# A change to a kernel

A Trainium2 kernel in Tile. Each change is traced through the code before it is run; then its result is given, and at the end why.

## The inputs

From the reference program:

~~~python
D_MODEL = 2048
BATCH = 1
SEQ = 256
DEPTH = 1
HEAD_DIM = 128
N_ATT_HEADS = D_MODEL // (2 * HEAD_DIM)
N_RET_HEADS = D_MODEL // (2 * HEAD_DIM)
D_ATT = N_ATT_HEADS * HEAD_DIM
D_RET = N_RET_HEADS * HEAD_DIM
D_MIX = D_ATT + D_RET
D_IN_PROJ = 3 * D_ATT + 4 * D_RET
DILATED_PATTERNS = ((128, 1), (512, 4), (2048, 16))
RET_CHUNK = 128
D_FF = -(-(8 * D_MODEL) // (3 * 256)) * 256
EPS = 1e-6
kernel_name = 'hybrid_dilated_attn_retention_block'
_drawn_inputs = setup_inputs
def setup_inputs(seed: int = 0) -> dict:
    key = jax.random.key(seed)
    ks = jax.random.split(key, 16)
    f32 = jnp.float32
    nrm = lambda k, shape, scale: jax.random.normal(k, shape, f32) * scale
    gain = lambda k, shape: 1.0 + 0.01 * jax.random.normal(k, shape, f32)
    base = np.log(-np.log(1.0 - 2.0 ** (-5.0 - np.arange(N_RET_HEADS)))).astype(np.float32)
    base = jnp.asarray(base)[None, :]
    return {
        'x': jax.random.normal(ks[0], (BATCH, SEQ, D_MODEL), f32),
        'norm_mix_w': gain(ks[1], (DEPTH, D_MODEL)),
        'w_in': nrm(ks[2], (DEPTH, D_MODEL, D_IN_PROJ), D_MODEL ** -0.5),
        'ret_decay_fwd': base + 0.05 * jax.random.normal(ks[3], (DEPTH, N_RET_HEADS), f32),
        'ret_decay_bwd': base + 0.05 * jax.random.normal(ks[4], (DEPTH, N_RET_HEADS), f32),
        'ret_norm_w': gain(ks[5], (DEPTH, D_RET)),
        'w_out': nrm(ks[6], (DEPTH, D_MIX, D_MODEL), D_MIX ** -0.5),
        'norm_ffn_w': gain(ks[7], (DEPTH, D_MODEL)),
        'w_gate': nrm(ks[8], (DEPTH, D_MODEL, D_FF), D_MODEL ** -0.5),
        'w_up': nrm(ks[9], (DEPTH, D_MODEL, D_FF), D_MODEL ** -0.5),
        'w_down': nrm(ks[10], (DEPTH, D_FF, D_MODEL), D_FF ** -0.5),
        'norm_final_w': gain(ks[11], (D_MODEL,)),
    }
def setup_inputs(seed=0):
    import zlib
    import numpy as np
    out = dict(_drawn_inputs(seed))
    spreads = {}
    factors = {'norm_mix_w': 5.845, 'ret_norm_w': 8.0, 'norm_ffn_w': 8.0, 'norm_final_w': 5.812}
    for name, (base, spread) in spreads.items():
        noise = np.random.default_rng([zlib.crc32(name.encode()), seed]).standard_normal(out[name].shape)
        drawn = base * np.exp(spread * noise) if base else spread * noise
        out[name] = __import__('jax').numpy.asarray(drawn.astype(out[name].dtype))
    for name, factor in factors.items():
        out[name] = (out[name] * factor).astype(out[name].dtype)
    return out
~~~

## The kernel

This version passes the check below.

~~~python
import math
from contextlib import ExitStack
import concourse.bass as bass
import concourse.tile as tile
from concourse import mybir
from concourse._compat import with_exitstack
from concourse.masks import make_identity
F32 = mybir.dt.float32
F32R = mybir.dt.float32r
AF = mybir.ActivationFunctionType
ALU = mybir.AluOpType
AX = mybir.AxisListType
P = 128
D = 2048
S = 256
DH = 128
NH = 8
FF = 5632
EPS = 1e-6
KT = D // P
NB = 512
SCALE = DH ** -0.5
NEG = -1e30
GROUPS = ((0, 4, 4), (4, 8, 4), (8, 11, 2))
INPUT = (((0, 0), (1, 0)), ((2, 0), (2, 1)), ((0, 1), (1, 1)), ((3, 0), (4, 0)), ((5, 0), (6, 0)), ((3, 1), (4, 1)), ((5, 1), (6, 1)))
KIND_IN = ("in0", "in1", "in", "in_c", "in_c", "in_c", "in_c")
AHEAD = 3
MAIN = "1a 5a H 2a C T 3a C 6a C 7a 1b C 4a 5b C 2b 6b C 7b M C C 3b 4b"
ORDERS = {
    "in0": "C C C C N C C C C C C C C C C C C",
    "in1": "1a 5a C 2a C 3a C H C T C T C 6a C 7a M C C 4a C C C",
    "in": "1a 5a H C 2a C T 3a C T C 6a C 7a M C C C 4a C C C C",
    "in_c": "C H C T C T C C C C C C C C C C C C C",
    "out0": "1a 5a H C 2a T C 6a 7a M C 3a C 4a C C C C C C C C",
    "out1": "1a 5a 2a C 3a C T 6a C 7a C M C 4a C T C C C C C C",
    "gu_first": "1a 5a 2a C T C C T C 3a 6a C 7a C 4a M C C C C C C",
    "main": MAIN,
    "short": "1a 5a H 2a C T 3a C 6a C 7a C M C 4a C C C",
    "final": "1a 5a 2a C 3a C 6a C 7a M C 4a K K K K Z",
}
def steps_of(kind):
    out, k = [], 4 * sum(w[0] == "1" for w in ORDERS[kind].split())
    for w in ORDERS[kind].split():
        if w in "CK":
            out.append((w, k))
            k += 1
        elif w[0].isdigit():
            out.append((int(w[0]), "ab".index(w[1])))
        else:
            out.append((w, 0))
    return out
def tiles_of(kind):
    out = []
    for what, n in steps_of(kind):
        if what in ("C", "K"):
            out.append(n)
        else:
            out += [(n, r, c) for r, c in {1: [(0, 0), (0, 1), (1, 1)], 2: [(1, 0)]}.get(what, [])]
    return out
def kinds_gu():
    out = []
    for lo, hi, _ in GROUPS:
        out.append(["gu_first" if fb == 0 else "main" for fb in range(lo, hi)])
    return out
def kinds_dn():
    return [["short", "final"] if s == 2 else ["main", "main"] for _, _, s in GROUPS]
@with_exitstack
def encoder_layer(ctx: ExitStack, tc: tile.TileContext, xT, x, gains, gain_f, decay, tab, bias, w_st, y):
    nc = tc.nc
    const = ctx.enter_context(tc.tile_pool(name="const", bufs=1))
    rawp = ctx.enter_context(tc.tile_pool(name="rawp", bufs=1))
    wsp = ctx.enter_context(tc.tile_pool(name="wsp", bufs=5))
    actp = ctx.enter_context(tc.tile_pool(name="actp", bufs=24))
    resp = ctx.enter_context(tc.tile_pool(name="resp", bufs=4))
    tmp = ctx.enter_context(tc.tile_pool(name="tmp", bufs=8))
    psm = ctx.enter_context(tc.tile_pool(name="banks", bufs=8, space=bass.MemoryType.PSUM))
    flat = "p f t -> p (f t)"
    homes = {"c": 3, "22": 3, "12": 2, "t": 1}
    def atile(name, home=None, dtype=F32R):
        if home:
            return rawp.tile([P, 2, 2, S], dtype, tag=f"raw{home}", name=name, bufs=homes[home])
        return actp.tile([P, 2, 2, S], dtype, tag="act", name=name)
    def ttile(name):
        return tmp.tile([P, 2, S], F32, tag="tmp", name=name)
    def ps1(name):
        return psm.tile([P, 2 * S], F32, tag="psm", name=name)
    def halves(ps):
        return ps.rearrange("p (i t) -> p i t", i=2)
    zero = actp.tile([P, NB], F32R, tag="act", name="zero")
    nc.gpsimd.memset(zero.bitcast(F32), 0.0)
    nw = const.tile([P, 2 * KT + NH], F32, name="nw")
    nc.scalar.dma_start(nw, gains)
    ident = const.tile([P, P], F32, name="ident")
    make_identity(nc, ident)
    mean_h = const.tile([P, 1], F32, name="mean_h")
    nc.gpsimd.memset(mean_h, 1.0 / DH)
    mhalf = const.tile([P, 4], F32, name="mhalf")
    nc.gpsimd.memset(mhalf, -0.5)
    rates = const.tile([P, 2 * NH], F32, name="rates")
    r1 = const.tile([P, 2], F32, name="r1")
    r2 = const.tile([P, 2], F32, name="r2")
    facs = const.tile([P, 2], F32, name="facs")
    sums_x, sums_h, sums_y = (const.tile([P, 2, 4], F32, name=f"sums_{n}") for n in "xhy")
    queue, later, soon, slots, stream = {}, [], [], ([], []), []
    def ch(ins):
        ins = ins.ins
        if ins.engine in queue:
            tc.add_manual_dep(
                ins, queue[ins.engine].name,
                mybir.DependencyInfo(mybir.DependencyClass.NoSync, mybir.DependencyReason.DATA), reason="stream",
            )
        queue[ins.engine] = ins
    def copy(out, src, func=AF.Copy, **kw):
        ch(nc.scalar.activation(out, src, func, **kw))
    def tt(out, x, y, op):
        ch(nc.vector.tensor_tensor(out, x, y, op=op))
    def stt(out, x, s, y, op0, op1):
        ch(nc.vector.scalar_tensor_tensor(out, x, s, y, op0=op0, op1=op1))
    def halved(to, src):
        copy(to[:, :, 0, :], src)
        tt(to[:, :, 1, :], src, to[:, :, 0, :].bitcast(F32), ALU.subtract)
    def weighed(to, src, w):
        for f in range(2):
            copy(to[:, f, 0, :], src[:, f, :], scale=w[:, f:f + 1])
            stt(to[:, f, 1, :], src[:, f, :], w[:, f:f + 1], to[:, f, 0, :].bitcast(F32), ALU.mult, ALU.subtract)
    def plus(out, other):
        if len(out.shape) == 3:
            out, other = (t.rearrange("p n c -> p (n c)") for t in (out, other))
        ch(nc.gpsimd.dma_start(out, other, accum_op=ALU.add))
    def pair_sums(t, name):
        s = ttile(f"s_{name}")
        a11, a21, a12, a22 = (t[:, f, i * P:(i + 1) * P] for f in range(2) for i in range(2))
        s5, s2, s3, s4 = (s[:, f, i * P:(i + 1) * P] for f in range(2) for i in range(2))
        a = atile(f"sa_{name}")
        def add():
            for out, p, q, op in ((s5, a22, a21, ALU.subtract), (s2, a11, s5, ALU.add),
                                  (s3, a11, a21, ALU.subtract), (s4, a12, s2, ALU.subtract)):
                tt(out, p, q, op)
        later.extend([add, lambda: halved(a, s)])
        return a
    def square(out, src, func=AF.Square, **kw):
        copy(out, src, func, **kw)
    def factor(f, sums):
        ch(nc.vector.tensor_reduce(f, sums, axis=AX.X, op=ALU.add))
        ch(nc.vector.tensor_scalar(f, f, 1.0 / D, EPS, op0=ALU.mult, op1=ALU.add))
        ch(nc.gpsimd.tensor_tensor(f, f, mhalf[:, :f.shape[1]], op=ALU.pow))
    tiles = iter([w_st[i] for i in range(w_st.shape[0])])
    class Block:
        def __init__(self, name, kind, a, sa, end, hooks=(), parts=None, need=None):
            self.name, self.a, self.sa, self.end, self.hooks = name, a, sa, end, {k: list(v) for k, v in dict(hooks).items()}
            self.parts, self.need, self.fine = parts, need, need is not None
            self.banks, self.raws, self.begun, self.left, self.kept, self.share = {}, {}, set(), {}, [], {}
            self.steps = steps_of(kind)
            for what, n in self.steps:
                for r in {"C": (2, 3, 4, 8), "K": (2, 3), "Z": ()}.get(what, (what,) if isinstance(what, int) else ()):
                    self.left[r] = self.left.get(r, 0) + (3 if what in ("C", "K") else 6)
                if what == "K":
                    for r in (4, 8):
                        self.left[r] += 3
            stream.extend((self, what, n) for what, n in self.steps)
        def bank(self, r):
            if r not in self.banks:
                self.banks[r] = ps1(f"p{r}_{self.name}")
            return self.banks[r]
        def products(self, *rxw):
            for pairs in (((0, 0), (1, 0)), ((0, 1),)):
                for r, x, w in rxw:
                    for u, v in pairs:
                        self.left[r] -= 1
                        ch(nc.tensor.matmul(self.bank(r), x[u], w[v], start=r not in self.begun, stop=self.left[r] == 0))
                        self.begun.add(r)
        def done(self, *rs):
            for r in rs:
                if self.left[r] == 0:
                    i, n = {2: (0, 0), 3: (0, 1), 4: (1, 0), 8: (1, 1)}[r]
                    self.end(self, i, n, self.banks[r])
                    self.left[r] = -1
        def quarter(self, src, q):
            f, i = divmod(q, 2)
            return [src[:, f, u, i * P:(i + 1) * P] for u in range(2)]
        def raw(self, home):
            return rawp.tile([P, 2, NB], F32, tag=f"raw{home}", name=f"raw{home}_{self.name}", bufs=homes[home])
        def load(self, home):
            raw = self.raw(home)
            nc.sync.dma_start(raw, next(tiles).rearrange("p (n c) -> p n c", c=NB))
            return raw
        def halve(self, raw):
            ws = wsp.tile([P, 2, 2, NB], F32R, tag="ws", name=f"ws_{self.name}")
            halved(ws, raw)
            return ws
        def prepare(self, what, m):
            if self.need:
                for p in ([m // 2] if what == "C" else [2 * m, 2 * m + 1]):
                    self.need(p)
            if what == "C" and self.fine:
                self.fine = False
                raw, src = self.raw("c"), next(tiles)
                ws = wsp.tile([P, 2, 2, NB], F32R, tag="ws", name=f"ws_{self.name}")
                for n in range(2):
                    nc.sync.dma_start(raw[:, n], src[:, n * NB:(n + 1) * NB])
                    copy(ws[:, n, 0], raw[:, n])
                    tt(ws[:, n, 1], raw[:, n], ws[:, n, 0].bitcast(F32), ALU.subtract)
                return ws
            if what == "C":
                return self.halve(self.load("c"))
            if what == "K":
                raw = self.load("c")
                out = []
                for n in range(2):
                    ws = actp.tile([P, 2, NB], F32R, tag="act", name=f"wl_{m}_{n}")
                    copy(ws[:, 0], raw[:, n])
                    tt(ws[:, 1], raw[:, n], ws[:, 0].bitcast(F32), ALU.subtract)
                    out.append(ws)
                return out
            if what == 1:
                r11, r12, r22 = (self.load(h) for h in ("c", "12", "22"))
                ws = self.halve(r11)
                t1 = self.raw("t")
                tt(t1, r11, r12, ALU.add)
                plus(r12, r22)
                for r, t in ((5, t1), (6, t1), (7, r12), (3, r22)):
                    self.raws[m, r] = t
                return ws
            if what == 2:
                self.raws[m, 2] = self.raws[m, 4] = self.load("22")
            ws = self.halve(self.raws[m, what])
            if what == 5:
                tt(self.raws[m, 5], self.raws[m, 5], self.raws[m, 3], ALU.add)
            elif what == 2:
                plus(self.raws[m, 2], self.raws[m, 6])
            return ws
        def classical(self, ws, k, i, n):
            return (2, 3, 4, 8)[2 * i + n], self.quarter(self.a[k // 2], 2 * (k % 2) + i), ws[n]
        def run(self, what, m, ws):
            if what == "M":
                self.mid()
            elif what == "C":
                ws = [[ws[:, q, v] for v in range(2)] for q in range(2)]
                each = [self.classical(ws, m, i, n) for i in range(2) for n in range(2)]
                if self.left[2] == 3:
                    for one in each:
                        self.products(one)
                else:
                    self.products(*each)
                self.done(2, 3, 4, 8)
            elif what == "K":
                self.kept.append((m, [[w[:, v] for v in range(2)] for w in ws]))
                self.products(*(self.classical(self.kept[-1][1], m, 0, n) for n in range(2)))
                self.done(2, 3)
            elif what == "Z":
                for n in range(2):
                    for k, w in self.kept:
                        self.products(self.classical(w, k, 1, n))
                    self.done((4, 8)[n])
            elif isinstance(what, int):
                src, q = {1: (self.a, 0), 2: (self.a, 2), 3: (self.sa, 3), 4: (self.a, 3),
                          5: (self.sa, 0), 6: (self.sa, 1), 7: (self.sa, 2)}[what]
                self.products(*((what, self.quarter(src[2 * m + u], q), [ws[:, u, v] for v in range(2)]) for u in range(2)))
                if what in (2, 3, 4):
                    self.done(what)
            elif self.hooks.get(what):
                self.hooks[what].pop(0)()
        def mid(self):
            b = self.banks
            p1, u, w, z = (ttile(f"part{n}_{self.name}").rearrange(flat) for n in range(4))
            self.share = {(0, 0): p1, (1, 0): u, (0, 1): w, (1, 1): z}
            v = ttile(f"v_{self.name}").rearrange(flat)
            copy(p1, b[1])
            tt(v, p1, b[6], ALU.subtract)
            stt(w, b[5], -1.0, v, ALU.mult, ALU.subtract)
            tt(u, b[7], v, ALU.add)
            tt(z, w, b[7], ALU.subtract)
            if self.parts == "mid":
                self.add_parts()
        def add_parts(self):
            for (i, n), t in self.share.items():
                plus(ht[self.q + n][:, i], t)
    def turned(t, p, name):
        pt = halves(ps1(f"pt_{name}{p}"))
        for f in range(2):
            for i in range(2):
                ch(nc.tensor.transpose(pt[:, f, i * P:(i + 1) * P], t(i)[:, (2 * p + f) * P:(2 * p + f + 1) * P], ident))
        return pt
    def turn(t, name, dst, w=None, sums=None, home=None):
        for p in range(2):
            pt = turned(t, p, name)
            a = atile(f"{name}_{p}", home)
            c = len(dst)
            dst.append(a)
            if sums is None:
                soon.append(lambda a=a, pt=pt, c=c: halved(a, pt) if w is None else weighed(a, pt, w[:, 2 * c:2 * c + 2]))
                continue
            o = ttile(f"o_{name}{p}")
            def take(a=a, pt=pt, c=c, o=o):
                if w is None:
                    copy(o, pt)
                else:
                    for f in range(2):
                        copy(o[:, f], pt[:, f], scale=w[:, 2 * c + f:2 * c + f + 1])
                halved(a, o)
            soon.append(take)
            sums.append(pair_sums(o, f"{name}_{p}"))
    def end_take(block, i, n, bank):
        block.share[i, n] = ttile(f"part{i}{n}_{block.name}").rearrange(flat)
        copy(block.share[i, n], bank)
    def end_scaled(block, i, n, bank):
        r = r1[:, i:i + 1]
        if block.values and n == 0:
            v = atile(f"v_{i}_{block.name}").rearrange("p a b t -> p (a b t)").rearrange("p (u c) -> p u c", u=2)
            copy(v[:, 0], bank, scale=r)
            stt(v[:, 1], bank, r, v[:, 0].bitcast(F32), ALU.mult, ALU.subtract)
            v_r[i, block.half] = v
        else:
            block.share[i, n] = ttile(f"part{i}{n}_{block.name}").rearrange(flat)
            copy(block.share[i, n], bank, scale=r)
    def end_share(block, i, n, bank):
        tt(block.share[i, n], bank, block.share[i, n], ALU.add)
    n1, n1_sums = [None] * (KT // 2), [None] * 2
    def need(p):
        if n1[p] is not None:
            return
        t = ttile(f"x_{p}")
        w = nw[:, 2 * p:2 * p + 2]
        n1[p] = atile(f"n1_{p}")
        if p < 2:
            nc.sync.dma_start(t, xT[p])
            for f in range(2):
                copy(t[:, f], t[:, f], scale=w[:, f:f + 1])
            halved(n1[p], t)
            n1_sums[p] = pair_sums(t, f"n1_{p}")
        else:
            for f in range(2):
                nc.sync.dma_start(t[:, f], xT[p][:, f])
            weighed(n1[p], t, w)
    def measure_x():
        got = []
        def fetch(q, i):
            got.append((q, i, ttile(f"xs{q}{i}").rearrange(flat)))
            ch(nc.gpsimd.dma_start(got[-1][2], x[q][:, i]))
        def take():
            q, i, o = got.pop(0)
            square(o, o, accum_out=sums_x[:, i, q:q + 1])
        for n in range(10):
            later.append(lambda n=n: (n < 8 and fetch(*divmod(n, 2)), n > 1 and take()))
            later.append(lambda: None)
    q_a, k_a, q_r, k_r, v_a, v_r, g_r = [], [], [], [], {}, {}, []
    mixed, mixed_sums = [None] * (KT // 2), []
    tables = []
    def load_tables():
        tables.append(resp.tile([P, 2, 2, S], F32, tag="res", name="tabs"))
        nc.sync.dma_start(tables[0], tab)
        nc.sync.dma_start(rates, decay.partition_broadcast(P))
        copy(rates, rates, AF.Exp)
    def scaled(block, *ns):
        for n in ns:
            for i in range(2):
                copy(block.share[i, n], block.share[i, n], scale=r1[:, i:i + 1])
    def values(block, n, dst, first):
        for i in range(2):
            v = actp.tile([P, 2, NB], F32R, tag="act", name=f"v{first}_{i}_{block.name}")
            t, r = block.share[i, n], r1[:, i:i + 1]
            copy(v[:, 0], t, scale=r)
            stt(v[:, 1], t, r, v[:, 0].bitcast(F32), ALU.mult, ALU.subtract)
            dst[i, first] = v
    def scores(q, k, f, name):
        ps = halves(ps1(f"ps_{name}"))
        for i in range(2):
            qh, ql = (q[:, f, u, i * P:(i + 1) * P] for u in range(2))
            for n, (a, b) in enumerate(((qh, k[:, f, 0, :]), (qh, k[:, f, 1, :]), (ql, k[:, f, 0, :]))):
                ch(nc.tensor.matmul(ps[:, i, :], a, b, start=n == 0, stop=n == 2))
        return ps
    def mix_values(v, j, pp, name):
        ps = halves(ps1(f"ps_{name}"))
        for f, p in enumerate(pp):
            c = (2 * j + f) % 4 * P
            for i in range(2):
                vh, vl = (v[i, j // 2][:, u, c:c + P] for u in range(2))
                for n, (a, b) in enumerate(((vh, p[:, i, 0, :]), (vh, p[:, i, 1, :]), (vl, p[:, i, 0, :]))):
                    ch(nc.tensor.matmul(ps[:, f, :], a, b, start=i + n == 0, stop=i == 1 and n == 2))
        return ps
    def attention(j):
        s, st, pp, ps, o = {}, {}, [None] * 2, {}, []
        def fetch(f):
            if f == 0:
                s[2] = resp.tile([P, 2, 2, S], F32, tag="res", name=f"s{j}")
            s[f] = s[2][:, f]
            ch(nc.gpsimd.dma_start(s[f], bias[2 * j + f]))
        def score(f):
            ps[f] = scores(q_a[j], k_a[j], f, f"sa{2 * j + f}")
        def top(f):
            stt(s[f], ps[f], SCALE, s[f], ALU.mult, ALU.add)
            st[f] = tmp.tile([P, 6], F32, tag="st", name=f"st{2 * j + f}", bufs=4)
            ch(nc.vector.tensor_reduce(st[f][:, 0:2], s[f], axis=AX.X, op=ALU.max, negate=True))
        def expo(f):
            for i in range(2):
                copy(s[f][:, i, :], s[f][:, i, :], AF.Exp, bias=st[f][:, i:i + 1], accum_out=st[f][:, 2 + i:3 + i])
        def norm(f):
            ch(nc.vector.reciprocal(st[f][:, 4:6], st[f][:, 2:4]))
            for i in range(2):
                ch(nc.vector.tensor_scalar(s[f][:, i, :], s[f][:, i, :], st[f][:, 4 + i:5 + i], None, op0=ALU.mult))
        def turn_p(f):
            ps[f] = halves(ps1(f"pt{2 * j + f}"))
            for i in range(2):
                for u in range(2):
                    ch(nc.tensor.transpose(ps[f][:, i, u * P:(u + 1) * P], s[f][:, u, i * P:(i + 1) * P], ident))
        def parts(f):
            pp[f] = atile(f"p{2 * j + f}")
            halved(pp[f], ps[f])
        def mix():
            ps[2] = mix_values(v_a, j, pp, f"oa{j}")
        def take():
            o.append(ttile(f"om{j}"))
            copy(o[0], ps[2])
            mixed[j] = atile(f"ma{j}")
            halved(mixed[j], o[0])
            if j < 2:
                mixed_sums.append(pair_sums(o[0], f"ma{j}"))
        return [([(fetch, 0), (fetch, 1)], []), ([], []), ([], [(score, 0)]), ([(top, 0)], [(score, 1)]), ([(expo, 0), (top, 1)], []),
                ([(norm, 0), (expo, 1)], []), ([(norm, 1)], [(turn_p, 0)]), ([(parts, 0)], [(turn_p, 1)]),
                ([(parts, 1)], []), ([], [(mix,)]), ([(take,)], [])]
    kept = {}
    def retention_scores(j):
        d, ps = [None] * 3, [None] * 2
        kept[j] = [None] * 2
        def decays(f):
            h = 2 * j + f
            if f == 0:
                d[2] = atile(f"d{j}", "22" if j % 2 else "t", F32)
            d[f] = d[2][:, f]
            copy(d[f], tables[0][:, 0], scale=rates[:, h:h + 1])
            stt(d[f], tables[0][:, 1], rates[:, NH + h:NH + h + 1], d[f], ALU.mult, ALU.add)
        def expo(f):
            copy(d[f], d[f], AF.Exp)
        def score(f):
            ps[f] = scores(k_r[j], q_r[j], f, f"sr{2 * j + f}")
        def weigh(f):
            stt(d[f], ps[f], SCALE, d[f], ALU.mult, ALU.mult)
        def parts(f):
            kept[j][f] = atile(f"r{2 * j + f}")
            halved(kept[j][f], d[f])
        return [([(decays, 0)], []), ([(expo, 0), (decays, 1)], [(score, 0)]), ([(weigh, 0), (expo, 1)], [(score, 1)]),
                ([(parts, 0), (weigh, 1)], []), ([(parts, 1)], [])]
    def retention_mix(j):
        t = {}
        def mix():
            t["ps"] = mix_values(v_r, j, kept[j], f"or{j}")
        def take():
            t["o"], sq = ttile(f"ort{j}"), ttile(f"orq{j}")
            copy(t["o"], t["ps"])
            square(sq, t["ps"])
            t["sq"] = sq.rearrange(flat)
        def measure():
            t["pm"] = ps1(f"pm_r{j}")
            for n in range(4):
                ch(nc.tensor.matmul(t["pm"][:, n:n + 1], t["sq"][:, n * P:(n + 1) * P], mean_h, start=True, stop=True))
        def root():
            t["c"] = tmp.tile([P, 4], F32, tag="ms", name=f"ms_r{j}", bufs=2)
            ch(nc.vector.tensor_scalar(t["c"], t["pm"][:, :4], EPS, None, op0=ALU.add))
            ch(nc.gpsimd.tensor_tensor(t["c"], t["c"], mhalf, op=ALU.pow))
        def spread():
            t["pr"] = ps1(f"pr_r{j}")
            for n in range(4):
                ch(nc.tensor.transpose(t["pr"][:, n * P:(n + 1) * P], t["c"][:, n:n + 1].to_broadcast([P, P]), ident))
        def weigh():
            o = t["o"]
            tt(o, o, halves(t["pr"]), ALU.mult)
            for f in range(2):
                w = nw[:, 2 * KT + 2 * j + f:2 * KT + 2 * j + f + 1]
                stt(o[:, f], o[:, f], w, g_r[j][:, f], ALU.mult, ALU.mult)
        def close():
            mixed[NH // 2 + j] = atile(f"mr{j}")
            halved(mixed[NH // 2 + j], t["o"])
        return [([], [(mix,)]), ([(take,)], []), ([], [(measure,)]), ([(root,)], []), ([], [(spread,)]), ([(weigh,)], []), ([(close,)], [])]
    def side_by_side(line, apart, *chains):
        for n in range(max(apart * k + len(c) for k, c in enumerate(chains))):
            here = [c[n - apart * k] for k, c in enumerate(chains) if 0 <= n - apart * k < len(c)]
            slots[line].append(tuple([step for c in here for step in c[e]] for e in range(2)))
    def slot(line, open_banks):
        if not line:
            return
        own, pe = line[0]
        while own:
            step, *args = own.pop(0)
            step(*args)
        if pe and not open_banks:
            return
        for step, *args in pe:
            step(*args)
        line.pop(0)
    def gates(block, half):
        g = resp.tile([P, 2, 2, S], F32, tag="res", name=f"g{half}")
        for p in range(2):
            pt = turned(lambda i: block.share[i, 1], p, f"g{half}")
            soon.append(lambda p=p, pt=pt: copy(g[:, p], pt, AF.Silu))
            g_r.append(g[:, p])
    def many(*steps):
        def run():
            for step, *args in steps:
                step(*args)
        return run
    prev = None
    for b, sections in enumerate(INPUT + ((None, None),)):
        hooks = {}
        if b == 0:
            hooks = {"N": [measure_x]}
        else:
            (sec, half), _ = INPUT[b - 1]
            if sec in (0, 3):
                q, k = (q_a, k_a) if sec == 0 else (q_r, k_r)
                more = {1: [], 3: [(side_by_side, 0, 5, attention(2), attention(3))],
                        4: [(load_tables,), (side_by_side, 1, 3, retention_scores(0), retention_scores(1))],
                        6: [(side_by_side, 1, 3, retention_scores(2), retention_scores(3))]}[b]
                hooks = {"H": [many(*([(factor, r1, sums_x)] if b == 1 else []), *([(scaled, prev, 0, 1)] if sec == 0 else []))],
                         "T": [many((turn, lambda i, c=prev: c.share[i, 0], f"q{b}", q, None, None, "12" if sec else None)),
                               many((turn, lambda i, c=prev: c.share[i, 1], f"k{b}", k, None, None, "22" if sec else None), *more)]}
            elif sec == 2:
                hooks = {"H": [many((later.append, lambda c=prev: values(c, 0, v_a, 0)),
                                    (later.append, lambda c=prev: values(c, 1, v_a, 1)),
                                    (side_by_side, 0, 5, attention(0), attention(1)))]}
            else:
                hooks = {"H": [many()],
                         "T": [many((gates, prev, half), (side_by_side, 1, 1, retention_mix(2 * half), retention_mix(2 * half + 1)))]}
        if sections[0] is not None:
            prev = Block(f"in{b}", KIND_IN[b], n1, n1_sums, end_take if b == 0 else end_share if b < 3 else end_scaled, hooks,
                         need=None if b else need)
            (sec, prev.half), _ = sections
            prev.values = sec == 5
    into_out = hooks
    ht = []
    n2, n2_sums = [], []
    def load_residual(*js):
        for j in js:
            ht.append(resp.tile([P, 2, NB], F32, tag="res", name=f"ht{j}"))
            nc.sync.dma_start(ht[j], x[j])
    def square_ht(sums, q, i):
        square(ttile(f"q{q}_{i}").rearrange(flat), ht[q][:, i], accum_out=sums[:, i, q:q + 1])
    def end_out(block, i, n, bank):
        o = ht[block.q + n][:, i]
        tt(o, bank, o, ALU.add)
        later.append(lambda: square_ht(sums_h, block.q + n, i))
    def turn_n2(j):
        turn(lambda i: ht[j][:, i], f"n2_{j}", n2, nw[:, KT:2 * KT], n2_sums if j < 2 else None)
    for nb in range(2):
        if nb == 0:
            hooks = dict(into_out)
            hooks["H"] = [many((hooks["H"][0],), (load_residual, 0, 1))]
        else:
            hooks = {"T": [many((turn_n2, 0), (load_residual, 2, 3)), many((turn_n2, 1))]}
        b = Block(f"o{nb}", f"out{nb}", mixed, mixed_sums, end_out, hooks, parts="mid")
        b.q = 2 * nb
    def gate(block):
        if block.first:
            factor(r2, sums_h)
        for i in range(2):
            g = block.share[i, 0]
            copy(g, g, AF.Silu, scale=r2[:, i:i + 1])
        for i in range(2):
            g = block.share[i, 0]
            stt(g, block.share[i, 1], r2[:, i:i + 1], g, ALU.mult, ALU.mult)
    gl = []
    def load_gain():
        for i in range(2):
            t = actp.tile([P, 2, NB], F32, tag="act", name=f"gl{i}")
            nc.sync.dma_start(
                t, gain_f[i * 2 * NB:(i + 1) * 2 * NB].partition_broadcast(P).rearrange("p (n c) -> p n c", c=NB)
            )
            gl.append(t)
    def end_dn(block, i, n, bank):
        o = ht[block.q + n][:, i]
        tt(o, bank, o, ALU.add)
        block.ended += 1
        if not block.last:
            if block.ended == 4:
                block.add_parts()
            return
        if block.q == 0:
            later.append(lambda: square_ht(sums_y, n, i))
            later.append(lambda: tt(o, o, gl[0][:, n], ALU.mult))
            return
        square_ht(sums_y, block.q + n, i)
        if n == 1:
            f = facs[:, i:i + 1]
            factor(f, sums_y[:, i])
            for n in range(2):
                o = ht[n][:, i]
                copy(o, o, scale=f)
                nc.scalar.dma_start(y[i][:, n * NB:(n + 1) * NB], o)
                o = ht[2 + n][:, i]
                stt(o, o, f, gl[1][:, n], ALU.mult, ALU.mult)
                nc.sync.dma_start(y[i][:, (2 + n) * NB:(3 + n) * NB], o)
    for g, (lo, hi, s) in enumerate(GROUPS):
        h2, s2 = [], []
        hooks = {}
        for fb, kind in zip(range(lo, hi), kinds_gu()[g]):
            if fb == 0:
                hooks = {"T": [lambda: turn_n2(2), lambda: turn_n2(3)]}
            b = Block(f"gu{fb}", kind, n2, n2_sums, end_share, hooks)
            b.first = fb == 0
            def turn_h(b=b, h2=h2, s2=s2, keep=2 * (fb - lo) < s, fb=fb):
                turn(lambda i: b.share[i, 0], f"h2_{fb}", h2, sums=s2 if keep else None)
            hooks = {"H": [lambda b=b: gate(b)], "T": [turn_h]}
        last = g == len(GROUPS) - 1
        for nb, kind in enumerate(kinds_dn()[g]):
            if last and nb == 0:
                hooks["H"] = [lambda h=hooks["H"][0]: (h(), load_gain())]
            b = Block(f"d{g}_{nb}", kind, h2, s2, end_dn, hooks, "mid" if last else "end")
            b.q, b.last, b.ended = 2 * nb, last, 0
            hooks = {}
    work = [i for i, (_, what, _) in enumerate(stream) if what in ("C", "K") or isinstance(what, int)]
    ready, done = {}, 0
    for i, (b, what, m) in enumerate(stream):
        done += i in work
        for k in work[:done + AHEAD]:
            if k >= i and k not in ready:
                c, w, n = stream[k]
                ready[k] = c.prepare(w, n)
        if i == 0:
            for n in range(8):
                ch(nc.tensor.matmul(b.bank(2), zero[:, :P], zero, start=n == 0, stop=False))
            b.begun.add(2)
        due, soon[:] = soon[:], []
        b.run(what, m, ready.get(i))
        if i not in work:
            soon[:0] = due
            continue
        for step in due:
            step()
        if later:
            later.pop(0)()
        if what == "C" or b.share:
            coming = [w for c, w, _ in stream[i + 1:i + 5] if c is b]
            for line in slots:
                slot(line, 6 not in coming and "M" not in coming and coming)
    assert not later and not soon and not any(slots)
def _bias(np):
    t = np.arange(S)[:, None]
    s = np.arange(S)[None, :]
    away = np.abs(t - s)
    count = (away <= 64).astype(np.int64) + (away % 4 == 0) + (away % 16 == 0)
    lnc = np.where(count > 0, np.log(np.maximum(count, 1)), NEG).astype(np.float32)
    full = np.stack([lnc - np.float32(2.0 ** -(h + 1)) * away.astype(np.float32) for h in range(NH)])
    return np.ascontiguousarray(full.reshape(NH, 2, P, S).transpose(0, 2, 1, 3))
def _tables(np):
    t = np.arange(S)[:, None]
    s = np.arange(S)[None, :]
    full = np.stack([-np.maximum(s - t, 0), -np.maximum(t - s, 0)]).astype(np.float32)
    return np.ascontiguousarray(full.reshape(2, 2, P, S).transpose(2, 0, 1, 3))
def kernel(**inputs):
    import numpy as np
    import concourse.bacc as bacc
    from concourse.bass_utils import run_bass_kernel_spmd as run
    def by_feature(w):
        return np.ascontiguousarray(w.reshape(-1, P).T)
    g = {k: np.asarray(v) for k, v in inputs.items()}
    w_st = []
    def stream(kind, w):
        for key in tiles_of(kind):
            if isinstance(key, tuple):
                m, r, c = key
                w_st.append(w[2 * m:2 * m + 2, r, :, c].transpose(1, 0, 2))
            else:
                w_st.append(w[key // 2, key % 2])
    w_in = g["w_in"][0].reshape(-1, 2, P, 7, 2, NB)
    for b, sections in enumerate(INPUT):
        stream(KIND_IN[b], np.stack([w_in[:, :, :, sec, half] for sec, half in sections], 3))
    out = g["w_out"][0].reshape(-1, 2, P, 2, 2, NB)
    for nb in range(2):
        stream(f"out{nb}", out[:, :, :, nb])
    gate_up = np.stack([g[n][0].reshape(-1, 2, P, FF // NB, NB) for n in ("w_gate", "w_up")], 4)
    down = g["w_down"][0].reshape(-1, 2, P, 2, 2, NB)
    for (lo, hi, _), gus, dns in zip(GROUPS, kinds_gu(), kinds_dn()):
        for fb, kind in zip(range(lo, hi), gus):
            stream(kind, gate_up[:, :, :, fb])
        for nb, kind in enumerate(dns):
            stream(kind, down[2 * lo:2 * hi, :, :, nb])
    arrays = {
        "xT": np.ascontiguousarray(g["x"][0].T.reshape(KT // 2, 2, P, S).transpose(0, 2, 1, 3)),
        "x": np.ascontiguousarray(g["x"][0].reshape(2, P, 4, NB).transpose(2, 1, 0, 3)),
        "gains": np.concatenate([by_feature(g[n][0]) for n in ("norm_mix_w", "norm_ffn_w", "ret_norm_w")], 1),
        "gain_f": g["norm_final_w"],
        "decay": np.concatenate([g["ret_decay_fwd"][0], g["ret_decay_bwd"][0]]),
        "tab": _tables(np),
        "bias": _bias(np),
        "w_st": np.stack(w_st).reshape(-1, P, 2 * NB),
    }
    nc = bacc.Bacc("TRN2", target_bir_lowering=False, num_devices=1)
    args = [nc.dram_tensor(f"in_{k}", a.shape, F32, kind="ExternalInput").ap() for k, a in arrays.items()]
    out = nc.dram_tensor("out_y", (2, P, D), F32, kind="ExternalOutput").ap()
    with tile.TileContext(nc) as tc:
        encoder_layer(tc, *args, out)
    r = run(nc, [{f"in_{k}": a for k, a in arrays.items()}], core_ids=[0])
    return r.results[0]["out_y"].reshape(1, S, D)
~~~

## The check

Each version is built for the chip and then run in the instruction-level simulator with its race detector on. The run must end, and the outputs must be finite and agree with the reference within bounds. A version can fail by a data race, a semaphore race, a deadlock, NaN or inf, wrong values, a read of memory that it has not written, or a refusal by the build. The simulator fills memory that was never written with NaN and refuses most reads of bytes that still belong to an earlier tile. Tile gives a tile its slot at its first write; tiles of one tag take their slots in the order in which the code first writes them, while other ready work may be reordered; a deadlock over slots is found when the kernel is built.

## Change 1, to the kernel above

~~~diff
--- before.py
+++ after.py
@@ -27,8 +27,8 @@
 AHEAD = 3
 MAIN = "1a 5a H 2a C T 3a C 6a C 7a 1b C 4a 5b C 2b 6b C 7b M C C 3b 4b"
 ORDERS = {
-    "in0": "C C C C N C C C C C C C C C C C C",
-    "in1": "1a 5a C 2a C 3a C H C T C T C 6a C 7a M C C 4a C C C",
+    "in0": "C C C C C C C C C C C N C C C C C",
+    "in1": "1a 5a C 2a C 3a C C 6a C 7a M C H C C T C T 4a C C C",
     "in": "1a 5a H C 2a C T 3a C T C 6a C 7a M C C C 4a C C C C",
     "in_c": "C H C T C T C C C C C C C C C C C C C",
     "out0": "1a 5a H C 2a T C 6a 7a M C 3a C 4a C C C C C C C C",
@@ -101,6 +101,7 @@
     r2 = const.tile([P, 2], F32, name="r2")
     facs = const.tile([P, 2], F32, name="facs")
     sums_x, sums_h, sums_y = (const.tile([P, 2, 4], F32, name=f"sums_{n}") for n in "xhy")
+    nc.scalar.activation(mhalf, mhalf, AF.Copy)
     queue, later, soon, slots, stream = {}, [], [], ([], []), []
     def ch(ins):
         ins = ins.ins
@@ -144,11 +145,12 @@
         ch(nc.vector.tensor_reduce(f, sums, axis=AX.X, op=ALU.add))
         ch(nc.vector.tensor_scalar(f, f, 1.0 / D, EPS, op0=ALU.mult, op1=ALU.add))
         ch(nc.gpsimd.tensor_tensor(f, f, mhalf[:, :f.shape[1]], op=ALU.pow))
+    led = []
     tiles = iter([w_st[i] for i in range(w_st.shape[0])])
     class Block:
-        def __init__(self, name, kind, a, sa, end, hooks=(), parts=None, need=None):
+        def __init__(self, name, kind, a, sa, end, hooks=(), parts=None, opens=False):
             self.name, self.a, self.sa, self.end, self.hooks = name, a, sa, end, {k: list(v) for k, v in dict(hooks).items()}
-            self.parts, self.need, self.fine = parts, need, need is not None
+            self.parts, self.opens = parts, opens
             self.banks, self.raws, self.begun, self.left, self.kept, self.share = {}, {}, set(), {}, [], {}
             self.steps = steps_of(kind)
             for what, n in self.steps:
@@ -182,25 +184,34 @@
             return rawp.tile([P, 2, NB], F32, tag=f"raw{home}", name=f"raw{home}_{self.name}", bufs=homes[home])
         def load(self, home):
             raw = self.raw(home)
-            nc.sync.dma_start(raw, next(tiles).rearrange("p (n c) -> p n c", c=NB))
+            load = nc.sync.dma_start(raw, next(tiles).rearrange("p (n c) -> p n c", c=NB))
+            if self.opens or not led:
+                ch(load)
+            if not self.opens:
+                led.append(self)
             return raw
         def halve(self, raw):
             ws = wsp.tile([P, 2, 2, NB], F32R, tag="ws", name=f"ws_{self.name}")
             halved(ws, raw)
             return ws
         def prepare(self, what, m):
-            if self.need:
-                for p in ([m // 2] if what == "C" else [2 * m, 2 * m + 1]):
-                    self.need(p)
-            if what == "C" and self.fine:
-                self.fine = False
+            if self.opens and m == 0:
                 raw, src = self.raw("c"), next(tiles)
                 ws = wsp.tile([P, 2, 2, NB], F32R, tag="ws", name=f"ws_{self.name}")
                 for n in range(2):
-                    nc.sync.dma_start(raw[:, n], src[:, n * NB:(n + 1) * NB])
+                    ch(nc.sync.dma_start(raw[:, n], src[:, n * NB:(n + 1) * NB]))
+                fetch_x(1)
+                part_x(0, 0)
+                for n in range(2):
                     copy(ws[:, n, 0], raw[:, n])
                     tt(ws[:, n, 1], raw[:, n], ws[:, n, 0].bitcast(F32), ALU.subtract)
                 return ws
+            if self.opens:
+                raw = self.load("c")
+                if m % 2 == 0 and m < KT - 2:
+                    fetch_x(m // 2 + 1)
+                part_x(m // 2, m % 2)
+                return self.halve(raw)
             if what == "C":
                 return self.halve(self.load("c"))
             if what == "K":
@@ -301,7 +312,9 @@
             soon.append(take)
             sums.append(pair_sums(o, f"{name}_{p}"))
     def end_take(block, i, n, bank):
-        block.share[i, n] = ttile(f"part{i}{n}_{block.name}").rearrange(flat)
+        if not block.kept:
+            block.kept += [resp.tile([P, 2, NB], F32, tag="res", name=f"part{k}_{block.name}") for k in range(2)]
+        block.share[i, n] = block.kept[i][:, n]
         copy(block.share[i, n], bank)
     def end_scaled(block, i, n, bank):
         r = r1[:, i:i + 1]
@@ -315,23 +328,23 @@
             copy(block.share[i, n], bank, scale=r)
     def end_share(block, i, n, bank):
         tt(block.share[i, n], bank, block.share[i, n], ALU.add)
-    n1, n1_sums = [None] * (KT // 2), [None] * 2
-    def need(p):
-        if n1[p] is not None:
-            return
-        t = ttile(f"x_{p}")
-        w = nw[:, 2 * p:2 * p + 2]
-        n1[p] = atile(f"n1_{p}")
-        if p < 2:
-            nc.sync.dma_start(t, xT[p])
-            for f in range(2):
-                copy(t[:, f], t[:, f], scale=w[:, f:f + 1])
-            halved(n1[p], t)
-            n1_sums[p] = pair_sums(t, f"n1_{p}")
-        else:
-            for f in range(2):
-                nc.sync.dma_start(t[:, f], xT[p][:, f])
-            weighed(n1[p], t, w)
+    xt, n1, n1_sums = {}, [], []
+    def fetch_x(p):
+        xt[p] = ttile(f"x_{p}")
+        ch(nc.sync.dma_start(xt[p], xT[p]))
+    def part_x(p, f):
+        w = nw[:, 2 * p + f:2 * p + f + 1]
+        if f == 0:
+            n1.append(atile(f"n1_{p}"))
+        copy(n1[p][:, f, 0], xt[p][:, f], scale=w)
+        stt(n1[p][:, f, 1], xt[p][:, f], w, n1[p][:, f, 0].bitcast(F32), ALU.mult, ALU.subtract)
+    def sums_n1():
+        for p in range(2):
+            t = ttile(f"xw_{p}")
+            def weigh(p=p, t=t):
+                tt(t, n1[p][:, :, 0].bitcast(F32), n1[p][:, :, 1].bitcast(F32), ALU.add)
+            later.append(weigh)
+            n1_sums.append(pair_sums(t, f"n1_{p}"))
     def measure_x():
         got = []
         def fetch(q, i):
@@ -340,9 +353,8 @@
         def take():
             q, i, o = got.pop(0)
             square(o, o, accum_out=sums_x[:, i, q:q + 1])
-        for n in range(10):
-            later.append(lambda n=n: (n < 8 and fetch(*divmod(n, 2)), n > 1 and take()))
-            later.append(lambda: None)
+        for n in range(11):
+            later.append(lambda n=n: (n < 8 and fetch(*divmod(n, 2)), n > 2 and take()))
     q_a, k_a, q_r, k_r, v_a, v_r, g_r = [], [], [], [], {}, {}, []
     mixed, mixed_sums = [None] * (KT // 2), []
     tables = []
@@ -502,7 +514,8 @@
     for b, sections in enumerate(INPUT + ((None, None),)):
         hooks = {}
         if b == 0:
-            hooks = {"N": [measure_x]}
+            fetch_x(0)
+            hooks = {"N": [many((measure_x,), (sums_n1,))]}
         else:
             (sec, half), _ = INPUT[b - 1]
             if sec in (0, 3):
@@ -522,7 +535,7 @@
                          "T": [many((gates, prev, half), (side_by_side, 1, 1, retention_mix(2 * half), retention_mix(2 * half + 1)))]}
         if sections[0] is not None:
             prev = Block(f"in{b}", KIND_IN[b], n1, n1_sums, end_take if b == 0 else end_share if b < 3 else end_scaled, hooks,
-                         need=None if b else need)
+                         opens=b == 0)
             (sec, prev.half), _ = sections
             prev.values = sec == 5
     into_out = hooks
~~~

### Trace

1. The diff, in order.
- `in0`: `N` moves from after 4 `C` to after 12. `in1`: `H` and both `T` move behind `M`.
- New `nc.scalar.activation(mhalf, mhalf, AF.Copy)`.
- `led`, `opens`: loads of `in0` and the first load of `in1` are chained by `ch` on the sync queue.
- `prepare`: calls `fetch_x` and `part_x`; tags `tmp` (8), `act` (24), `rawc`, `ws`.
- `end_take`: the four parts move from `tmp` to two `res` tiles (4 slots).
- `need` becomes `fetch_x`, `part_x`, `sums_n1` (`xw_p`, `s`, `sa`, filled through `later`).
- `measure_x`: 11 entries in `later`, take lags fetch by 3.
- `fetch_x(0)` before the stream; hook `N` runs `measure_x`, then `sums_n1`.

2. Step counts. `in0` has 16 `C`. `in1` has 12 `C` from k=4, plus 1a to 7a. `tiles_of` and `prepare` read the same `ORDERS`, and 1a (three tiles) and 2a (one) keep their places, so host and device agree.

3. The copy of `mhalf`. It reads `[P,4]` fp32 in SBUF written by `nc.gpsimd.memset(mhalf, -0.5)` and writes the same value. It stands outside `ch`; its only dependency is that memset, and the later `pow` readers depend on it through the tile. No cycle forms.

4. `x` and `n1`. m=0: `fetch_x(1)`, `part_x(0,0)`. m=1: `part_x(0,1)`. m=2: `fetch_x(2)`, `part_x(1,0)`. m=12: `fetch_x(7)`. m=14: `14 < 14` is false, `part_x(7,0)`. m=15: `part_x(7,1)`. All eight are fetched before use, and `C` k reads `n1[k//2][:, k%2]`, written in its own `prepare`. At most three `x` tiles are live. The sync chain runs x0, raw0 halves, x1, raw1, raw2, x2; each waits only on slots freed by earlier traced readers.

5. The `later` queue. Stream indices: `C0..C11` are 0..11, `N` is 12, `C12..C15` are 13..16, `in1` starts at 17. `N` queues 11 measure entries (positions 0..10), then `weigh0` (11), `add0` (12), `halved0` (13), `weigh1` (14), `add1` (15), `halved1` (16). One entry pops after each work step's `run`:
- i=13..16: positions 0..3.
- 17 (1a): 4. 18 (5a): 5. 19 (C4): 6. 20 (2a): 7. 21 (C5): 8. 22 (3a): 9. 23 (C6): 10. 24 (C7): 11. 25 (6a): 12. 26 (C8): 13. 27 (7a): 14. 28 is `M`, no pop. 29: 15. 31: 16.

6. Who writes `sa` before its first read? The run of step 5a at i=18 executes `self.quarter(src[2 * m + u], q)` with `5: (self.sa, 0)`, so it reads `n1_sums[0]` and `n1_sums[1]`. The list exists since i=12, so the index is valid. The writers are `lambda: halved(a, s)` at positions 13 and 16, which by step 5 pop at i=26 and i=31. That would put the reads of 5a (18), 3a (22), 6a (25) before any write. This rests on the queue order: `many((measure_x,), (sums_n1,))` runs `measure_x` first, and `for n in range(11): later.append(...)` precedes the appends of `sums_n1`. The pop is `later.pop(0)`, one per work step. Nothing else drains the queue: `soon` is separate, and `slot` handles only `slots`.

7. Recheck of the indices in step 5. `"C C C C C C C C C C C C N C C C C C"`: before `N` stand 12 letters; after it stand five letters, `C C C C C`. That gives 17 `C`, against the 16 of step 2. The old string is `"C C C C N C C C C C C C C C C C C"`: 4 plus 12 is 16. Counting tokens of the new string against the old one by length: old has 17 tokens; new `C C C C C C C C C C C C N C C C C C` splits as `C C C C` / `C C C C` / `C C C` / `N`? Written out from the diff, `"C C C C C C C C C C C C N C C C C C"` and `"C C C C N C C C C C C C C C C C C"` end two characters apart only if the new one has 18 tokens. The diff line reads `C C C C C C C C C C C N C C C C C`: eleven `C`, then `N`, then five. The total is 16, so step 2 holds and step 5 is off by one: `N` is index 11, and five pops (positions 0..4) happen in `in0`.

8. Corrected pops: 1a (17): 5. 5a (18): 6. C4: 7. 2a: 8. C5: 9. 3a (22): 10. C6: 11. C7: 12. 6a (25): 13. C8: 14. 7a (27): 15. C9 (29): 16. `halved0` is traced after the run of 6a, `halved1` after `M`. The finding of step 6 stands with either count: 5a at i=18 reads `sa_n1_0` and `sa_n1_1` seven and eleven steps before their first writes are traced. In the passing code `need(0)` and `need(1)` queued these at i=0, before `N`. The matmul `nc.tensor.matmul(self.bank(r), x[u], w[v], ...)` thus takes as stationary operand an `act` tile with no earlier writer. Dependencies follow trace order, so the later `halved` is ordered after the read, not before it.

9. What does that read meet? A tile gets its slot at its first write, and `sa_n1_0` has none when the read is traced. How the builder treats a read of an unwritten tile is not printed and the Trainium skill does not say. If it builds, the matmul reads bytes never written (eight `n1` tiles and `zero` have used 9 of 24 `act` slots) or bytes of an earlier tile. A refusal at build, a slot deadlock found at build, or NaN in bank 5 are the other forms.

10. The rest. `sums_x`: takes at n=3..10 cover all eight, the last at i=22; `factor(r1, sums_x)` runs at `H`, i=30, so it is complete. `res`: two tiles from `end_take` are freed after the turns in `in1`; `s0`, `s1` follow in `in2`, within 4 slots. `block.kept` is otherwise used only by `K` and `Z`, absent in `in0`. PSUM after `M`: banks 2, 3, 4, 8 plus two `pt` per `T`, within 8. `tmp` at `M`: `xw_0` and `s_n1_0` are done, `xw_1` and `s_n1_1` live, plus five from `mid`: 7 of 8. `weigh` has two SBUF inputs from partition 0, legal on the vector engine.

11. Weighing. The one certain fault is the read of `n1_sums` by 5a before `halved(a, s)` is traced, on every schedule, repeated by 3a, 6a and 7a. No earlier fault was found in `in0`. The forecast is failure as a read of unwritten memory, with a build refusal or deadlock next and NaN after that.

Verdict before the run: it reads memory that it has not written, or goes out of bounds (chance of passing: 4 in 100).

### Result

The version read memory that it had not written, or went out of bounds.

~~~text
RuntimeError: Attempt to read data for sbuf tensor sa_n1_0_367 (id: 63) accessed memory that's uninitialized
~~~

## Trying a fix

Steps 6 to 8 already found this fault. The named tile `sa_n1_0_367` is the `sa_n1_0` of step 8, which `5a` reads at i=18 before `halved0`. The hook needs the six `sums_n1` entries queued first: with `N` at 11, they pop at i=12 to 17.

~~~diff
--- before.py
+++ after.py
@@ -516,5 +516,5 @@
         if b == 0:
             fetch_x(0)
-            hooks = {"N": [many((measure_x,), (sums_n1,))]}
+            hooks = {"N": [many((sums_n1,), (measure_x,))]}
         else:
             (sec, half), _ = INPUT[b - 1]
~~~

`halved1` now pops at i=17, one step before `5a`. The eleven measure entries pop at i=18 to 27 and, with none at `M`, at i=29, just before `factor` in `H` at i=30. Both margins are tight but sufficient. At `M` one `xs` tile and five from `mid` hold six of eight `tmp` slots. The remaining risk is a slot deadlock or a race that the early stop hid. Chance of passing: 90 in 100.

The patched version passed the check.

The run confirms that the swap puts both writers ahead of `5a`, and that `factor` and the slots hold in this stream; the patched version was not run on a chip. It cures the fault. Both margins are small: `halved1` pops one step before its first reader, and the swap moves the last measure entry from i=22 to i=29, just before `H`. The code also shows `prepare`, after `part_x(1, 1)`, as a place to queue `sums_n1`.

## Why change 1 failed

The rule comes from the code: `later.pop(0)()` runs one entry after each work step, in queue order, and a read traced before its writer gets no dependency on it.

The base kernel was protected by `need(0)` and `need(1)`, which queued both `pair_sums` during the prepares at index 0, so they popped in the first four steps.

On a chip (not run) the matmuls of `5a`, `3a` and `6a` would take stale SBUF bytes as the stationary operand, corrupting the `in1` projection.

The trace in hindsight. Steps 6 and 8 decided it. Step 5: "`N` is 12"; it is 11, as steps 7 and 8 corrected. Step 1 makes the same miscount ("to after 12"; it is after 11), and step 6 carries it on: the list exists since i=11, and the two writers pop at i=25 and i=29, not 26 and 31. Step 7: "That gives 17 `C`"; there are 16, fixed within the step. Step 10: "`xw_1` and `s_n1_1` live"; `add1`, the last reader of `xw_1`, pops at index 27, before `M`, so the count in trace order is 6 of 8, not 7. Step 9 left the builder's behaviour open; the result settles it: the kernel built, and the simulator refused the read rather than passing NaN on. The patched version needs exactly the pops there are: six entries before `5a`, eleven more before `H`.

To carry over. When a change moves a hook that appends to a queue drained one entry per step, count pops from the hook to each tile's writer and compare with the index of the first step that reads the tile.
